# A change to a kernel

A Trainium2 kernel in Tile for eight cores. Each change is traced through the code before it is run; then its result is given, and at the end why.

## The inputs

From the reference program:

~~~python
D_MODEL = 1024
BATCH = 1
SEQ = 2048
DEPTH = 1
MIX_WIDTH = D_MODEL
GLA_WIDTH = MIX_WIDTH // 2
GMLP_WIDTH = MIX_WIDTH - GLA_WIDTH
GLA_HEADS = 4
GLA_DV = GLA_WIDTH // GLA_HEADS
GLA_DK = GLA_DV // 2
GLA_KEY_WIDTH = GLA_HEADS * GLA_DK
GLA_LOWRANK = 16
GLA_TAU = 16.0
GLA_CHUNK = 64
GMLP_GROUPS = 4
GMLP_GROUP_DIM = GMLP_WIDTH // GMLP_GROUPS
GMLP_CHUNK = 128
D_FF = int(math.ceil(8 * D_MODEL / 3 / 256) * 256)
EPS = 1e-6
PROJ_SIZES = [GLA_KEY_WIDTH, GLA_KEY_WIDTH, GLA_WIDTH, GLA_WIDTH,
              GLA_LOWRANK, GLA_LOWRANK, 2 * GMLP_WIDTH]
PROJ_WIDTH = sum(PROJ_SIZES)
PROJ_SPLITS = [int(v) for v in np.cumsum(PROJ_SIZES)[:-1]]
kernel_name = "hybrid_gla_gmlp_encoder_block"
_first_inputs = setup_float32
_narrow_inputs = setup_float32
~~~

The reference program's inputs, by name, type and shape, before any split over the cores:

~~~text
x: bfloat16 [1, 2048, 1024]
norm1_g: bfloat16 [1, 1024]
w_in: bfloat16 [1, 1024, 2592]
w_decay_f: bfloat16 [1, 16, 256]
b_decay_f: bfloat16 [1, 256]
w_decay_b: bfloat16 [1, 16, 256]
b_decay_b: bfloat16 [1, 256]
gla_norm_g: bfloat16 [1, 512]
gmlp_ln_g: bfloat16 [1, 512]
gmlp_ln_b: bfloat16 [1, 512]
w_spatial: bfloat16 [1, 4, 128, 128]
b_spatial: bfloat16 [1, 4, 128]
w_out: bfloat16 [1, 1024, 1024]
norm2_g: bfloat16 [1, 1024]
w_gate: bfloat16 [1, 1024, 2816]
w_up: bfloat16 [1, 1024, 2816]
w_down: bfloat16 [1, 2816, 1024]
final_norm_g: bfloat16 [1024]
~~~

## The kernel

This version passes the check below.

~~~python
import numpy as np
import ml_dtypes
from contextlib import ExitStack
from concourse import bass, mybir
from concourse.libnrt import (
    PhysicalAddress,
    get_dma_mask_from_physical,
    logical_to_physical_core_id,
)
BF = mybir.dt.bfloat16
F32 = mybir.dt.float32
U16 = mybir.dt.uint16
ACT = mybir.ActivationFunctionType
ALU = mybir.AluOpType
ENG = mybir.EngineType
EPS = 1e-6
NW = 18
def input_shard_spec():
    return {"x": (None, ("core_a", "core_b", "hbm"), None)}
def _core_tables():
    m = np.ones((8, 2, 8, 8), np.float32)
    v = np.zeros((8, 2, 8), np.float32)
    for r in range(8):
        for j in range(8):
            v[r, 0, j] = j < r
            v[r, 1, j] = j > r
            for i in range(8):
                m[r, 0, j, i] = not j < i < r
                m[r, 1, j, i] = not r < i < j
    return np.concatenate([m.reshape(8, 128), v.reshape(8, 16)], axis=1)
def _constants():
    s = np.arange(128)[:, None]
    t = np.arange(128)[None, :]
    mf = (s <= t) * 1.0 - (s <= 63)
    mb = (s >= t) * 1.0 - (s >= 64)
    kf = (s <= t) * 1.0
    kb = (s >= t) * 1.0
    one = np.ones(128)
    ex = np.zeros((128, 2, 2, 8))
    cm = [(s[:, 0] <= 63) * 1.0, (s[:, 0] >= 64) * 1.0]
    for d in range(2):
        near, far = (0, 1) if d == 0 else (1, 0)
        ex[:, near, d, near] += cm[d]
        ex[:, far, d, far] += cm[d]
        ex[:, near, d, far] += one
        ex[:, near, d, 2 + near] += one - cm[d]
        ex[:, far, d, 2 + near] += one
        ex[:, far, d, 2 + far] += one - cm[d]
        ex[:, near, d, 4] += one - cm[d]
        ex[:, far, d, 4] += cm[d]
        ex[:, :, d, 5] = 1.0
    return np.concatenate([mf, mb, kf, kb, ex.reshape(128, 32)], axis=1).astype(ml_dtypes.bfloat16)
def kernel(tc, ins, outs):
    nc = tc.nc
    out = outs[0]
    x = ins["x"]
    sy, act, dve, pe, pool = nc.sync, nc.scalar, nc.vector, nc.tensor, nc.gpsimd
    groups = [list(range(8))]
    table = nc.inline_tensor(_core_tables(), name="core_tables")
    consts = nc.inline_tensor(_constants(), name="consts")
    pid = nc.gpsimd.partition_id()
    with ExitStack() as es:
        es.enter_context(tc.manual_schedule(engines={ENG.PE, ENG.Activation, ENG.DVE, ENG.Pool, ENG.SP}))
        cst = es.enter_context(tc.sbuf_pool(name="cst", bufs=1))
        wp = es.enter_context(tc.sbuf_pool(name="wp", bufs=NW))
        wk = es.enter_context(tc.sbuf_pool(name="wk", bufs=1))
        rot = es.enter_context(tc.sbuf_pool(name="rot", bufs=3))
        ga_cm = tc.sbuf_pool(name="ga", bufs=1)
        ga = ga_cm.__enter__()
        ps = es.enter_context(tc.psum_pool(name="ps", bufs=6))
        psh = es.enter_context(tc.psum_pool(name="psh", bufs=2))
        def P(shape=(128, 512), dtype=F32, hold=False):
            pl = psh if hold else ps
            return pl.tile(list(shape), dtype, name="hold" if hold else "mm")
        xs = wk.tile([128, 2, 1024], BF, name="xs")
        warm = cst.tile([128, 512], BF, name="warm")
        dve.memset(warm[:], 0.0)
        cb = cst.tile([128, 544], BF, name="cb")
        gv_rows = cst.tile([8, 128], BF, name="gv_rows")
        gv_more = cst.tile([128, 128], BF, name="gv_more")
        wdec = cst.tile([97, 512], BF, name="wdec")
        dve.memset(wdec[:], 0.0)
        ident = cst.tile([128, 128], BF, name="ident")
        pool.dma_start(out=gv_rows[0:8, :], in_=ins["norm1_g"][:, :].rearrange("l (k p) -> (l k) p", p=128))
        pool.memset(ident[:], 1.0)
        pool.affine_select(out=ident[:], in_=ident[:], compare_op=ALU.is_equal, fill=0.0,
                           base=0, pattern=[[-1, 128]], channel_multiplier=1)
        for half in range(2):
            sy.dma_start(out=xs[:, 0, half * 512 : half * 512 + 512], in_=x[0, 0:128, half * 512 : half * 512 + 512])
        sy.dma_start(out=xs[:, 1, :], in_=x[0, 128:256, :])
        act.preload_act_table_set("natural_log_exp_and_others")
        w_in = ins["w_in"][0]
        def follow(ld, after):
            if after is not None:
                tc.add_manual_dep(ld.ins, after.ins.name, mybir.DependencyInfo(
                    mybir.DependencyClass.Sync, mybir.DependencyReason.DATA), reason="exchange first")
        def load_cols(w, c0, after=None):
            t = wp.tile([128, 8, 256], BF, name="w")
            follow(sy.dma_start(
                out=t[:], in_=w[:, c0 : c0 + 256].rearrange("(k p) n -> p k n", p=128)
            ), after)
            return t
        def load_wide(w, k0, c0, nk=4, nn=512, after=None):
            t = wp.tile([128, nk, nn], BF, name="w")
            follow(sy.dma_start(
                out=t[:],
                in_=w[k0 * 128 : (k0 + nk) * 128, c0 : c0 + nn].rearrange("(k p) n -> p k n", p=128),
            ), after)
            return t
        wv = []
        wlr = cst.tile([128, 8, 32], BF, name="wlr")
        for h in range(2):
            t = wp.tile([128, 4, 512], BF, name="w")
            wv.append(t)
            for k2 in range(2):
                r0 = 512 * h + 256 * k2
                sy.dma_start(out=t[:, 2 * k2 : 2 * k2 + 2, :],
                             in_=w_in[r0 : r0 + 256, 512:1024].rearrange("(k p) n -> p k n", p=128))
                if h == 0 and k2 == 1:
                    sy.dma_start(out=wlr[:], in_=w_in[:, 1536:1568].rearrange("(k p) n -> p k n", p=128))
        sy.dma_start(out=wdec[96:97, 0:256], in_=ins["b_decay_f"][:, :])
        sy.dma_start(out=wdec[96:97, 256:512], in_=ins["b_decay_b"][:, :])
        wkk = load_cols(w_in, 256)
        sy.dma_start(out=cb[:], in_=consts[:, :])
        wq = load_cols(w_in, 0)
        wsp = cst.tile([128, 4, 4, 32], BF, name="wsp")
        bsp = cst.tile([128, 512], BF, name="bsp")
        lnb = cst.tile([128, 512], BF, name="lnb")
        pool.dma_start(out=wdec[0:16, 0:256], in_=ins["w_decay_f"][0])
        pool.dma_start(out=wdec[16:32, 256:512], in_=ins["w_decay_b"][0])
        ex0 = ga.tile([128, 8], U16, name="ex0")
        ev0 = ga.tile([128, 8, 8], U16, name="ev0")
        ex = ga.tile([128, 512], U16, name="ex")
        ev = ga.tile([128, 8, 512], U16, name="ev")
        cx = ExitStack()
        cc = cx.enter_context(tc.collective(replica_groups=groups, sems=2, shared_outs=[ev0[:], ev[:]]))
        pool.memset(gv_more[:], 0.0)
        pool.dma_start(out=gv_more[0:8, :], in_=ins["norm2_g"][:, :].rearrange("l (k p) -> (l k) p", p=128))
        pool.dma_start(out=gv_more[8:12, :], in_=ins["gla_norm_g"][:, :].rearrange("l (k p) -> (l k) p", p=128))
        pool.dma_start(out=gv_more[12:16, :], in_=ins["gmlp_ln_g"][:, :].rearrange("l (k p) -> (l k) p", p=128))
        pool.dma_start(out=bsp[:], in_=ins["b_spatial"][:, :, :].rearrange("l g i -> l (g i)").to_broadcast([128, 512]))
        tab = cst.tile([128, 144], F32, name="tab")
        pool.dma_start(out=tab[:], in_=table[bass.ds(pid, 1), :].to_broadcast([128, 144]))
        wgv = [load_wide(w_in, 4 * h, 2080) for h in range(2)]
        for b in range(4):
            sy.dma_start(out=wsp[32 * b : 32 * b + 32].rearrange("p g b j -> p (g b) j"),
                         in_=ins["w_spatial"][0].rearrange("g (b i) j -> i (g b) j", i=32)[:, :, 32 * b : 32 * b + 32])
        pool.dma_start(out=lnb[:], in_=ins["gmlp_ln_b"][:, :].to_broadcast([128, 512]))
        dmat = [cb[:, 0:128], cb[:, 128:256]]
        msk = cb[:, 256:512].rearrange("p (d t) -> p d t", d=2)
        excol = cb[:, 512:544].rearrange("p (n d c) -> p n d c", n=2, d=2)
        onesb = cst.tile([128, 128], BF, name="onesb")
        dve.memset(onesb[:], 1.0)
        epst = cst.tile([128, 1], F32, name="epst")
        dve.memset(epst[:], EPS)
        lnq = cst.tile([128, 1], F32, name="lnq")
        dve.memset(lnq[:], float(np.log(0.125)))
        sameb = cst.tile([128, 32], BF, name="sameb")
        same = cst.tile([128, 4, 32], F32, name="same")
        mh = cst.tile([128, 1], F32, name="mh")
        dve.memset(mh[:], -0.5)
        mark = cst.tile([1, 1], F32, name="mark")
        lrT = cst.tile([97, 256], BF, name="lrT")
        dve.memset(lrT[96:97, :], 1.0)
        def same_tokens():
            dve.tensor_copy(sameb[:], ident[:, 0:32])
            for b in range(1, 4):
                dve.tensor_add(sameb[:], sameb[:], ident[:, 32 * b : 32 * b + 32])
            dve.tensor_copy(same[:], sameb[:].rearrange("p (o t) -> p o t", o=1).to_broadcast([128, 4, 32]))
        wps = P()
        def spin(n):
            for _ in range(n):
                pe.matmul(wps[:], warm[:, 0:128], warm[:], start=True, stop=True)
        spin(4)
        junk = wk.tile([128, 1024], BF, name="junk")
        lo, hi = slice(0, 512), slice(512, 1024)
        def sumsq_act(dst, src, cs):
            act.activation(junk[:, cs], src, ACT.Square, accum_out=dst)
        rs1 = wk.tile([128, 2], F32, name="rs1")
        dg1 = wk.tile([128, 2, 128], BF, name="dg1")
        for t in range(2):
            sumsq_act(rs1[:, t : t + 1], xs[:, t, :], slice(0, 1024))
        g1_ps = P((128, 8), BF)
        g1 = cst.tile([128, 8], BF, name="g1")
        hT = ga.tile([128, 8, 256], BF, name="hT")
        xT = wk.tile([128, 8, 256], BF, name="xT")
        tps = {}
        for t in range(2):
            ts = slice(t * 128, (t + 1) * 128)
            for half in range(2):
                pt = tps[t, half] = P((128, 4, 128), BF)
                for kk in range(4):
                    k = 4 * half + kk
                    pe.transpose(pt[:, kk, :], xs[:, t, k * 128 : (k + 1) * 128], ident[:])
                if (t, half) == (0, 0):
                    pe.transpose(g1_ps[:], gv_rows[0:8, :], ident[0:8, 0:8])
                    dve.tensor_copy(g1[:], g1_ps[:])
                ks = slice(4 * half, 4 * half + 4)
                dve.tensor_tensor(hT[:, ks, ts], pt[:],
                                  g1[:, ks].rearrange("p (k o) -> p k o", o=1).to_broadcast([128, 4, 128]), ALU.mult)
        act.activation(rs1[:], rs1[:], ACT.Ln, bias=epst[:], scale=1.0 / 1024)
        act.activation(rs1[:], rs1[:], ACT.Exp, scale=-0.5)
        for t in range(2):
            dve.tensor_scalar(dg1[:, t, :], ident[:], rs1[:, t : t + 1], None, ALU.mult)
        for g in range(1, 3):
            act.copy(wdec[32 * g : 32 * g + 32, :], wdec[0:32, :])
        for t in range(2):
            for half in range(2):
                act.copy(xT[:, 4 * half : 4 * half + 4, t * 128 : (t + 1) * 128], tps[t, half][:])
        def fm(pt, w, h, src=None, ks=range(8)):
            src = hN if src is None else src
            for k in ks:
                pe.matmul(pt[:, h, :], w[:, k, h * 128 : (h + 1) * 128], src[:, k, :],
                          start=k == 0, stop=k == 7)
        def tm(w2, t, pt, ks=range(8), src=None):
            src = hN if src is None else src
            for k in ks:
                pe.matmul(pt[:], src[:, k, t * 128 : (t + 1) * 128], w2[k // 4][:, k % 4, :],
                          start=k == 0, stop=k == 7)
            return pt
        v_ps = [P(hold=True) for _ in range(2)]
        for t in range(2):
            tm(wv, t, v_ps[t], range(4 - 2 * t), hT)
        lr_ps = P((96, 256))
        for k in range(8):
            pe.matmul(lr_ps[32 * (k % 3) : 32 * (k % 3) + 32, :], wlr[:, k, :], hT[:, k, :], start=k < 3, stop=k >= 5)
        rr = wk.tile([128, 256], BF, name="rr")
        r_ps = P((128, 256))
        for t in range(2):
            pe.matmul(r_ps[:, t * 128 : (t + 1) * 128], onesb[:], dg1[:, t, :], start=True, stop=True)
        tm(wv, 1, v_ps[1], range(2, 4), hT)
        dve.tensor_copy(rr[:], r_ps[:])
        dve.tensor_tensor(lrT[0:96, :], lr_ps[:], rr[0:96, :], ALU.mult)
        hN = ga.tile([128, 8, 256], BF, name="hN")
        for k in range(0, 8, 4):
            dve.tensor_tensor(hN[:, k : k + 4, :], hT[:, k : k + 4, :],
                              rr[:].rearrange("p (o t) -> p o t", o=1).to_broadcast([128, 4, 256]), ALU.mult)
        rr2 = rr[:].rearrange("p (o t) -> p o t", o=1).to_broadcast([128, 2, 256])
        tm(wv, 0, v_ps[0], range(4, 6), hT)
        tm(wv, 1, v_ps[1], range(4, 6), hT)
        z_ps = []
        for n in range(2):
            zt = P()
            pe.matmul(zt[:], lrT[:, n * 128 : (n + 1) * 128], wdec[:], start=True, stop=True)
            z_ps.append(zt)
        for t in range(2):
            tm(wv, t, v_ps[t], range(6, 8), hT)
        k_ps = P((128, 2, 256))
        for h in range(2):
            fm(k_ps, wkk, h, hT)
        q_ps = P((128, 2, 256))
        fm(q_ps, wq, 0)
        kr = ga.tile([128, 2, 256], BF, name="kr")
        qr = ga.tile([128, 2, 256], BF, name="qr")
        ab = ga.tile([128, 2, 512], F32, name="ab")
        la = ga.tile([128, 2, 512], BF, name="la")
        for n in range(2):
            act.activation(ab[:, n, :], z_ps[n][:], ACT.Abs)
        for n in range(2):
            act.activation(ab[:, n, :], ab[:, n, :], ACT.Exp, scale=-1.0)
        for n in range(2):
            act.activation(ab[:, n, :], ab[:, n, :], ACT.Ln, bias=1.0)
            dve.scalar_tensor_tensor(la[:, n, :], z_ps[n][:], 0.0, ab[:, n, :], ALU.min, ALU.subtract)
        dve.tensor_tensor(kr[:], k_ps[:], rr2, ALU.mult)
        xp_ps = P((128, 4, 8))
        cum = [P((128, 4, 128)) for _ in range(2)]
        for n in range(2):
            for dp in range(4):
                pe.matmul(cum[n][:, dp, :], la[:, n, dp * 128 : (dp + 1) * 128], dmat[dp // 2], start=True, stop=True)
            if n == 0:
                fm(q_ps, wq, 1, ks=range(4))
        for dp in range(4):
            for n in range(2):
                pe.matmul(xp_ps[:, dp, 0:6], la[:, n, dp * 128 : (dp + 1) * 128], excol[:, n, dp // 2, 0:6],
                          start=n == 0, stop=n == 1)
        fm(q_ps, wq, 1, ks=range(4, 8))
        e1 = ga.tile([128, 2, 512], BF, name="e1")
        e2 = ga.tile([128, 2, 512], BF, name="e2")
        ea = ga.tile([128, 4, 6], F32, name="ea")
        kt = ga.tile([128, 2, 4, 128], BF, name="kt")
        qt = ga.tile([128, 2, 4, 128], BF, name="qt")
        kct = ga.tile([128, 2, 4, 128], BF, name="kct")
        v_sb = ga.tile([128, 2, 512], BF, name="v_sb")
        def both_dirs(p, n):
            return p[:, :, n * 128 : (n + 1) * 128].rearrange("p (o r) t -> p o r t", o=1).to_broadcast([128, 2, 2, 128])
        def four(a):
            return a.rearrange("p (d r t) -> p d r t", d=2, r=2)
        act.mul(v_sb[:, 0, :], v_ps[0][:], rs1[:, 0:1])
        kp = [P((128, 4, 128), BF) for _ in range(2)]
        for n in range(2):
            act.activation(e2[:, n, :], cum[n][:].rearrange("p a t -> p (a t)"), ACT.Exp, scale=-1.0 / 16)
            dve.tensor_tensor(kt[:, n].rearrange("p (d r) t -> p d r t", d=2), both_dirs(kr, n),
                              four(e2[:, n, :]), ALU.mult)
        act.activation(ea[:], xp_ps[:, :, 0:6], ACT.Exp, scale=1.0 / 16)
        dve.tensor_copy(ex0[:].bitcast(F32), ea[:, :, 5:6].rearrange("p a o -> p (a o)"))
        inc0 = cc.remote_dma_broadcast_einops(ev0[:], ex0[:], remote_sem=cc.sems[0], repeat="R p f -> S p R f")
        cc.wait_inc(cc.sems[0], inc0, acquire=[ev0[:]])
        sent0 = pool.memset(mark[:], 0.0)
        tmp2 = ga.tile([128, 2, 8, 128], BF, name="tmp2")
        pool.memset(tmp2[:, :, 7, :], 0.0)
        wgu = [load_cols(w_in, 1568 + 256 * h, after=sent0) for h in range(2)]
        act.mul(v_sb[:, 1, :], v_ps[1][:], rs1[:, 1:2])
        for n in range(2):
            act.activation(e1[:, n, :], cum[n][:].rearrange("p a t -> p (a t)"), ACT.Exp, bias=lnq[:],
                           scale=1.0 / 16)
        dve.tensor_copy(qr[:], q_ps[:])
        gv_ps = [P()]
        tm(wgv, 0, gv_ps[0], range(4))
        for n in range(2):
            for dp in range(4):
                pe.transpose(kp[n][:, dp, :], kt[:, n, dp, :], ident[:])
            dve.tensor_copy(kct[:, n], kp[n][:])
        gvt = cst.tile([128, 16], F32, name="gvt")
        gvt_ps = P((128, 16))
        pe.matmul(gvt_ps[:], gv_more[:], ident[:, 0:16], start=True, stop=True)
        act.copy(gvt[:], gvt_ps[:])
        tm(wgv, 0, gv_ps[0], range(4, 6))
        for n in range(2):
            dve.tensor_tensor(qt[:, n].rearrange("p (d r) t -> p d r t", d=2), both_dirs(qr, n),
                              four(e1[:, n, :]), ALU.mult)
        st = []
        for n in range(2):
            s_ = P((128, 4, 128), hold=True)
            for dp in range(4):
                for hp in range(2):
                    h = 2 * (dp % 2) + hp
                    pe.matmul(s_[hp * 64 : hp * 64 + 64, dp, :], kct[:, n, dp, hp * 64 : hp * 64 + 64],
                              v_sb[:, n, h * 128 : (h + 1) * 128], start=True, stop=True)
            st.append(s_)
        tm(wgv, 0, gv_ps[0], range(6, 8))
        glah = cst.tile([128, 4], F32, name="glah")
        qg = cst.tile([128, 4, 128], F32, name="qg")
        wspT = cst.tile([128, 4, 128], BF, name="wspT")
        dve.transpose(wspT[:].rearrange("p g (b i) -> p g b i", b=4), wsp[:])
        gv_ps.append(P())
        tm(wgv, 1, gv_ps[1])
        sx = ga.tile([128, 4, 128], BF, name="sx")
        s0 = ga.tile([128, 4, 128], F32, name="s0")
        e3 = ex[:].bitcast(BF).rearrange("p (a v) -> p a v", v=128)
        for dp in range(4):
            act.mul(s0[:, dp, :], st[0][:, dp, :], ea[:, dp, 2:3])
            dve.scalar_tensor_tensor(e3[:, dp, :], st[1][:, dp, :], ea[:, dp, 3:4], s0[:, dp, :], ALU.mult, ALU.add)
        inc1 = cc.remote_dma_broadcast_einops(ev[:], ex[:], remote_sem=cc.sems[1], repeat="R p f -> S p R f")
        sent = pool.memset(mark[:], 0.0)
        act.preload_act_table_set("gelu_and_others")
        q_g = P((128, 4, 128))
        for g in range(4):
            pe.matmul(q_g[:, g, :], lnb[:, g * 128 : (g + 1) * 128], wspT[:, g, :], start=True, stop=True)
        qn = ga.tile([128, 4, 128], BF, name="qn")
        for dp in range(4):
            near = dp // 2
            pool.tensor_scalar(qn[:, dp, :], qt[:, near, dp, :], ea[:, dp, near : near + 1], None, ALU.mult)
        vn = ga.tile([128, 2, 512], BF, name="vn")
        z = [rot.tile([128, 512], BF, name="zg") for _ in range(2)]
        ba = rot.tile([128, 2, 2], F32, name="ba")
        rv = rot.tile([128, 2], F32, name="rv")
        def gate_stats(t):
            act.activation(z[t][:], gv_ps[t][:], ACT.Gelu)
        def gate_moments(t):
            bs = rot.tile([128, 6], F32, name="bs")
            dve.bn_stats(bs[:], z[t][:])
            dve.bn_aggr(ba[:, t, :], bs[:])
            if t == 1:
                pool.tensor_scalar(rv[:], ba[:, :, 1], EPS, None, ALU.add)
                pool.tensor_tensor(rv[:], rv[:], mh[:].to_broadcast([128, 2]), ALU.pow)
        def gate_norm(t):
            dve.tensor_scalar(vn[:, t, :], z[t][:], ba[:, t, 0:1], rv[:, t : t + 1], ALU.subtract, ALU.mult)
        w_out = ins["w_out"][0]
        whg = [load_cols(w_in, 1024 + 256 * h, after=sent) for h in range(2)]
        wo = {}
        for c in (2, 3, 0, 1):
            wo[c] = load_wide(w_out, 2 * c, 0, nk=2, nn=1024, after=sent)
        evb = ev0[:].bitcast(F32)
        wt = ga.tile([128, 4, 8, 8], F32, name="wt")
        wj = ga.tile([128, 4, 8], F32, name="wj")
        for dp in range(4):
            d = dp // 2
            dve.tensor_tensor(
                wt[:, dp, :, :],
                evb[:, :, dp : dp + 1].rearrange("p i o -> p o i").to_broadcast([128, 8, 8]),
                tab[:, d * 64 : (d + 1) * 64].rearrange("p (j i) -> p j i", i=8), ALU.max)
        for w in (4, 2, 1):
            dve.tensor_tensor(wt[:, :, :, 0:w], wt[:, :, :, 0:w], wt[:, :, :, w : 2 * w], ALU.mult)
        for d in range(2):
            dve.tensor_tensor(wj[:, 2 * d : 2 * d + 2, :], wt[:, 2 * d : 2 * d + 2, :, 0],
                              tab[:, 128 + 8 * d : 136 + 8 * d].rearrange("p (o j) -> p o j", o=1).to_broadcast([128, 2, 8]),
                              ALU.mult)
        for t in range(2):
            gate_stats(t)
        for t in range(2):
            gate_moments(t)
        dve.tensor_tensor(qg[:].rearrange("p g i -> p (g i)"), q_g[:].rearrange("p g i -> p (g i)"), bsp[:], ALU.add)
        act.mul(glah[:], gvt[:, 8:12], 0.5)
        for dp in range(4):
            act.mul(sx[:, dp, :], st[dp // 2][:, dp, :], ea[:, dp, 4:5])
        sin = ga.tile([128, 4, 128], BF, name="sin")
        def weigh_act(dp):
            for j in range(1, 8):
                act.mul(tmp2[:, dp - 2, j - 1, :], ev[:, j, dp * 128 : (dp + 1) * 128].bitcast(BF), wj[:, dp, j : j + 1])
        def add_dve(dp):
            t = tmp2[:, dp - 2]
            dve.tensor_tensor(t[:, 0:4, :], t[:, 0:4, :], t[:, 4:8, :], ALU.add)
            dve.tensor_tensor(t[:, 0:2, :], t[:, 0:2, :], t[:, 2:4, :], ALU.add)
            dve.tensor_tensor(sin[:, dp, :], t[:, 0, :], t[:, 1, :], ALU.add)
        tmp = ga.tile([128, 7, 128], F32, name="tmp")
        def fold_pool(dp):
            pool.tensor_tensor(tmp[:], ev[:, 0:7, dp * 128 : (dp + 1) * 128].bitcast(BF),
                               wj[:, dp, 0:7].rearrange("p (j o) -> p j o", o=1).to_broadcast([128, 7, 128]), ALU.mult)
            pool.tensor_tensor(tmp[:, 0:3, :], tmp[:, 0:3, :], tmp[:, 3:6, :], ALU.add)
            for j in (1, 2):
                pool.tensor_tensor(tmp[:, 0, :], tmp[:, 0, :], tmp[:, j, :], ALU.add)
            pool.tensor_tensor(sin[:, dp, :], tmp[:, 0, :], tmp[:, 6, :], ALU.add)
        cc.wait_inc(cc.sems[1], inc1, acquire=[ev[:]])
        cx.close()
        weigh_act(2)
        for dp in range(2):
            fold_pool(dp)
        pr = {}
        for n in range(2):
            scs = [P((128, 2, 2, 128)) for _ in range(2)]
            for d in range(2):
                for r in range(2):
                    for hp in range(2):
                        pp = slice(hp * 64, hp * 64 + 64)
                        dp = 2 * d + r
                        pe.matmul(scs[hp][:, d, r, :], kt[pp, n, dp, :], qt[pp, n, dp, :], start=True, stop=True)
            for hp in range(2):
                p2 = rot.tile([128, 2, 2, 128], BF, name="p2")
                dve.tensor_tensor(p2[:], scs[hp][:],
                                  msk.rearrange("p d (o t) -> p d o t", o=1).to_broadcast([128, 2, 2, 128]), ALU.mult)
                p_ = ga.tile([128, 2, 128], BF, name=f"pr{n}{hp}")
                dve.tensor_tensor(p_[:], p2[:, 0], p2[:, 1], ALU.add)
                pr[n, hp] = p_
            if n == 0:
                for t in range(2):
                    gate_norm(t)
        uT = ga.tile([128, 4, 256], BF, name="uT")
        u_ps = [P((128, 2, 256)) for _ in range(2)]
        for h in range(2):
            for i in range(2):
                fm(u_ps[h], wgu[h], i)
        for h in range(2):
            act.activation(uT[:, 2 * h : 2 * h + 2, :], u_ps[h][:], ACT.Gelu)
        add_dve(2)
        weigh_act(3)
        sg = ga.tile([128, 4, 256], BF, name="sg")
        sgh = ga.tile([128, 4, 256], BF, name="sgh")
        yT = wk.tile([128, 8, 256], BF, name="yT")
        def spatial():
            sps = [P((128, 2, 2, 128)) for _ in range(2)]
            for g in range(4):
                for t in range(2):
                    pe.matmul(sps[g // 2][:, g % 2, t, :], vn[:, t, g * 128 : (g + 1) * 128], wspT[:, g, :],
                              start=True, stop=True)
            sbs = []
            for g in range(5):
                if g < 4:
                    sb = rot.tile([128, 2, 128], BF, name="sb")
                    dve.scalar_tensor_tensor(sb[:], sps[g // 2][:, g % 2], gvt[:, 12 + g : 13 + g],
                                             qg[:, g : g + 1, :].to_broadcast([128, 2, 128]), ALU.mult, ALU.add)
                    sbs.append(sb)
                if g > 0:
                    dve.tensor_tensor(yT[:, 3 + g, :], sbs[g - 1][:].rearrange("p t i -> p (t i)"),
                                      uT[:, g - 1, :], ALU.mult)
        hg_ps = []
        for h in range(2):
            pt = P((128, 2, 256))
            for i in range(2):
                fm(pt, whg[h], i)
            if h == 0:
                spatial()
            th = rot.tile([128, 2, 256], F32, name="th")
            act.activation(th[:], pt[:], ACT.Tanh, scale=0.5)
            for r in range(2):
                gh = glah[:, 2 * h + r : 2 * h + r + 1]
                if h == 0:
                    act.activation(sgh[:, r, :], th[:, r, :], ACT.Identity, bias=gh, scale=gh)
                else:
                    pool.tensor_scalar(sgh[:, 2 + r, :], th[:, r, :], gh, gh, ALU.mult, ALU.add)
            hg_ps.append(pt)
        wg = ins["w_gate"][0]
        wu = ins["w_up"][0]
        wd = ins["w_down"][0]
        oT = [P((128, 2, 256), hold=True) for _ in range(2)]
        for h in range(4):
            o = oT[h % 2][:, h // 2, :]
            vs = slice(h * 128, (h + 1) * 128)
            for n in range(2):
                pe.matmul(o[:, n * 128 : (n + 1) * 128], v_sb[:, n, vs], pr[n, h % 2][:, h // 2, :],
                          start=(h < 2 and n == 0), stop=False)
        wo_ps = {}
        def wout(b, ks, ffs=range(2)):
            if b not in wo_ps:
                wo_ps[b] = P((128, 2, 256))
            for ff in ffs:
                f = 2 * b + ff
                for k in ks:
                    pe.matmul(wo_ps[b][:, ff, :], wo[k // 2][:, k % 2, f * 128 : (f + 1) * 128], yT[:, k, :],
                              start=(k == 4 and ff == 0), stop=(k == 3 and ff == 1))
        y_b = (4, 5, 6, 7)
        snf = ga.tile([128, 4, 128], BF, name="snf")
        for dp in (2, 0, 1, 3):
            if dp == 1:
                add_dve(3)
            far = 1 - dp // 2
            dve.scalar_tensor_tensor(snf[:, dp, :], sin[:, dp, :], ea[:, dp, far : far + 1],
                                     sx[:, dp, :], ALU.mult, ALU.add)
        dve.tensor_tensor(sg[:, 0:2, :], sgh[:, 0:2, :], hg_ps[0][:], ALU.mult)
        act.preload_act_table_set("natural_log_exp_and_others")
        dve.tensor_tensor(sg[:, 2:4, :], sgh[:, 2:4, :], pt[:], ALU.mult)
        wout(0, y_b)
        wout(1, y_b, (0,))
        wout(1, y_b[:1], (1,))
        for dp, n in ((2, 1), (0, 0), (2, 0), (0, 1), (1, 0), (3, 1), (1, 1), (3, 0)):
            for hp in range(2):
                pp = slice(hp * 64, hp * 64 + 64)
                lhs, rhs = (sin, qn[pp, dp, :]) if n == dp // 2 else (snf, qt[pp, n, dp, :])
                pe.matmul(oT[hp][:, dp % 2, n * 128 : (n + 1) * 128], lhs[pp, dp, :], rhs,
                          start=False, stop=(dp, n) == (3, 0))
        wout(1, y_b[1:], (1,))
        wout(2, y_b[:3], (0,))
        osq = ga.tile([128, 2, 512], BF, name="osq")
        rb = ga.tile([128, 2, 512], F32, name="rb")
        rbb = ga.tile([128, 2, 512], BF, name="rbb")
        on = ga.tile([128, 2, 512], BF, name="on")
        for i in range(2):
            act.activation(osq[:, i, :], oT[i][:].rearrange("p r t -> p (r t)"), ACT.Square)
            dve.tensor_tensor(on[:, i, :].rearrange("p (r t) -> p r t", r=2), oT[i][:], sg[:, i:4:2, :], ALU.mult)
        for i in range(2):
            sp = P()
            pe.matmul(sp[:], onesb[:], osq[:, i, :], start=True, stop=True)
            if i == 0:
                wout(2, y_b[3:], (0,))
                wout(2, y_b, (1,))
            else:
                wout(3, y_b)
            cuts = [slice(256 * r, 256 * r + 256) for r in range(2)] if i == 0 else [slice(0, 512)]
            for cs in cuts:
                act.activation(rb[:, i, cs], sp[:, cs], ACT.Ln, bias=epst[:], scale=1.0 / 128)
            for cs in cuts:
                act.activation(rbb[:, i, cs], rb[:, i, cs], ACT.Exp, scale=-0.5)
            for cs in cuts:
                dve.tensor_tensor(yT[:, i + cs.start // 128 : i + cs.stop // 128 : 2, :],
                                  on[:, i, cs].rearrange("p (r t) -> p r t", t=256),
                                  rbb[:, i, cs].rearrange("p (r t) -> p r t", t=256), ALU.mult)
        x2T = wk.tile([128, 8, 256], BF, name="x2T")
        h2T = wk.tile([128, 8, 256], BF, name="h2T")
        xsq = xs[:].rearrange("p a (b c) -> p (a b) c", c=256)
        rr_2 = wk.tile([128, 256], F32, name="rr_2")
        def scale(f):
            dve.tensor_scalar(h2T[:, f, :], x2T[:, f, :], gvt[:, f : f + 1], None, ALU.mult)
        def residual(b):
            fs = slice(2 * b, 2 * b + 2)
            dve.tensor_tensor(x2T[:, fs, :], wo_ps[b][:], xT[:, fs, :], ALU.add)
            for f in {0: (0,), 1: (1, 2, 3)}.get(b, (2 * b, 2 * b + 1)):
                scale(f)
            act.activation(xsq[:, fs, :], x2T[:, fs, :], ACT.Square)
        for b in range(3):
            wout(b, (0, 2))
        for b in range(3):
            wout(b, (1, 3))
            residual(b)
        wout(3, (0, 2, 1, 3))
        residual(3)
        ga_cm.__exit__(None, None, None)
        fb = es.enter_context(tc.sbuf_pool(name="fb", bufs=1, reuse_waits="tile"))
        nu = 8
        rcv = [fb.tile([128, 8, 256], BF, name=f"rcv{i}") for i in range(nu)]
        cc = es.enter_context(tc.collective(replica_groups=groups, sems=nu, shared_outs=[r_[:] for r_ in rcv]))
        aT = fb.tile([128, 22, 256], BF, name="aT")
        xb = fb.tile([128, nu, 8, 32], BF, name="xb")
        sets = (range(0, 4), range(4, nu))
        xm = [fb.tile([128, 4, len(cs), 2, 32], BF, name=f"xm{i}") for i, cs in enumerate(sets)]
        def blocks(i, b, q):
            return (xm[i][32 * q : 32 * q + 32, b],
                    xb[32 * b : 32 * b + 32, sets[i].start : sets[i].stop, 2 * q : 2 * q + 2, :])
        def across(i, eng):
            for r in range(1, 4):
                for q in range(4):
                    dst, src = blocks(i, (q + r) % 4, q)
                    eng.dma_start(out=dst, in_=src)
        def within(i):
            for q in range(4):
                dve.tensor_copy(*blocks(i, q, q))
        def gate_up(cg, cu, h, pt, ks=range(8)):
            for i, w in enumerate((cg, cu)):
                for k in ks:
                    pe.matmul(pt[:, i, :], w[:, k, h * 128 : (h + 1) * 128], h2T[:, k, :],
                              start=(k == 0 and i == 0), stop=(k == 7 and i == 1))
            return pt
        def swiglu(pt, m):
            sgl = rot.tile([128, 2, 256], F32, name="sgl")
            dve.tensor_tensor(sgl[:, 0, :], pt[:, 0, :], rr_2[:], ALU.mult)
            act.activation(sgl[:, 1, :], sgl[:, 0, :], ACT.Silu)
            dve.tensor_tensor(sgl[:, 1, :], sgl[:, 1, :], rr_2[:], ALU.mult)
            dve.tensor_tensor(aT[:, m, :], pt[:, 1, :], sgl[:, 1, :], ALU.mult)
        ffn_w = []
        for c in range(11):
            ffn_w.append((load_cols(wg, 256 * c), load_cols(wu, 256 * c)))
            if c == 0:
                continue
            if c == 1:
                cg, cu = ffn_w[0]
                second = ffn_w[1]
                third = P((128, 2, 256))
                first = [P((128, 2, 256)) for _ in range(2)]
                for ks in (range(4), range(4, 6), range(6, 8)):
                    for h in range(2):
                        gate_up(cg, cu, h, first[h], ks)
                for w in (4, 2, 1):
                    dve.tensor_tensor(xsq[:, 0:w, :], xsq[:, 0:w, :], xsq[:, w : 2 * w, :], ALU.add)
                gate_up(*second, 0, third, range(8))
                ssq = P((128, 256))
                pe.matmul(ssq[:], onesb[:], xsq[:, 0, :], start=True, stop=True)
                act.activation(rr_2[:], ssq[:], ACT.Ln, bias=epst[:], scale=1.0 / 1024)
                act.activation(rr_2[:], rr_2[:], ACT.Exp, scale=-0.5)
                act.preload_act_table_set("silu_and_others")
                for h in range(2):
                    swiglu(first[h], h)
            for t in {2: (0, 1), 3: (2, 3), 4: (4,), 5: (5,), 6: (6, 7)}.get(c, ()):
                dve.transpose(xb[:, t], x2T[:, :, 32 * t : 32 * t + 32])
            if c == 3:
                across(0, pool)
            if c in (7, 8):
                within(c - 7)
            if c == 9:
                same_tokens()
            for h in range(2):
                swiglu(third if (c, h) == (1, 0) else gate_up(*ffn_w[c], h, P((128, 2, 256))), 2 * c + h)
        wdc = [load_wide(wd, 2 * c, 0, nk=2, nn=1024) for c in range(11)]
        fin = ins["final_norm_g"][:].rearrange("(o n) -> o n", o=1)
        gain = fb.tile([128, 256], BF, name="gain")
        for q in range(4):
            sy.dma_start(out=gain[32 * q : 32 * q + 32, :], in_=fin[:, 256 * q : 256 * q + 256].to_broadcast([32, 256]))
        across(1, sy)
        act.preload_act_table_set("sqrt_and_others")
        def x2_tokens(ui):
            return xm[ui // 4][:, :, ui % 4].rearrange("p b k j -> p k b j")
        def by_block(y):
            return y.rearrange("p (k b j) -> p k b j", b=4, j=32)
        early = (6, 7)
        un_ps = {ui: P((128, 256), hold=True) for ui in early}
        at = [0] * nu
        def advance(ui, to):
            ks = range(at[ui], to)
            at[ui] = to
            if ui not in un_ps:
                un_ps[ui] = P((128, 256))
            ts = slice(32 * ui, 32 * ui + 32)
            for k in ks:
                for q in range(4):
                    o = un_ps[ui][32 * q : 32 * q + 32, :]
                    pe.matmul(o, aT[:, k, ts], wdc[k // 2][:, k % 2, q * 256 : q * 256 + 256],
                              start=k == 0, stop=k == 21 or ui in early and k == 0,
                              skip_group_check=ui in early and k > 0)
        for k in range(16):
            for ui in range(2):
                advance(ui, k + 1)
        ahead = [((1, 22), (2, 5)), ((2, 21),), ((3, 17), (6, 1)), ((4, 14), (7, 1)), ((5, 12),), ((6, 12),), ((7, 8),)]
        for ui in range(nu):
            last = ui == nu - 1
            x3 = fb.tile([128, 256], BF if ui in early else F32, name=f"x3{ui}")
            ss = fb.tile([128, 1], F32, name=f"ss{ui}")
            rs = fb.tile([128, 1], F32, name=f"rs{ui}")
            res = rcv[ui][:, 0, :]
            advance(ui, 22)
            y = un_ps[ui][:]
            if ui not in early:
                dve.tensor_tensor(by_block(x3[:]), by_block(y), x2_tokens(ui), ALU.add)
                y = x3[:]
            sumsq_act(ss[:], y, slice(0, 256))
            if not last:
                lo = fb.tile([128, 1], BF, name=f"lo{ui}")
                hi = ss[:].bitcast(BF)[:, 1:2]
                dve.tensor_tensor(lo[:], ss[:], hi, ALU.subtract)
            dve.tensor_tensor(x3[:], y, gain[:], ALU.mult)
            sp = P((128, 1))
            if last:
                pe.matmul(sp[:], same[:].rearrange("p b t -> p (b t)").bitcast(mybir.dt.float32r),
                          ss[:].bitcast(mybir.dt.float32r), start=True, stop=True)
            else:
                for step in ahead[ui]:
                    advance(*step)
                for i, part in enumerate((hi, lo[:])):
                    for q in range(4):
                        pe.matmul(sp[32 * q : 32 * q + 32, :], sameb[:], part, start=i == 0, stop=i == 1)
            act.activation(rs[:], sp[:], ACT.Sqrt, bias=epst[:], scale=1.0 / 1024)
            dve.reciprocal(rs[:], rs[:])
            dve.tensor_scalar(res, x3[:], rs[:], None, ALU.mult)
            if ui + 4 in early:
                y = un_ps[ui + 4][:]
                dve.tensor_tensor(by_block(y), by_block(y), x2_tokens(ui + 4), ALU.add)
            rows = out[0].rearrange("(r t) (q c) -> q t r c", r=8, q=4)[:, 32 * ui : 32 * ui + 32]
            for arm in tc.SwitchCoreId([ENG.Pool, ENG.SP], n=128):
                rank = arm.logical % 8
                if rank == 0:
                    lanes = 0
                    for r in range(1, 8):
                        sp_ = logical_to_physical_core_id(arm.logical + r, arm.node_id_4, trn_type="TRN2")
                        lanes += bin(get_dma_mask_from_physical(sp_, arm.pa.phys)).count("1")
                    cc.wait_entry_barrier(synchronizes=[rcv[ui][:]])
                    cc.wait_inc(cc.sems[ui], lanes, acquire=[rcv[ui][:]])
                    for q in range(4):
                        sy.dma_start(out=rows[q], in_=rcv[ui][32 * q : 32 * q + 32, :, :])
                else:
                    if last:
                        for u in range(nu - 1):
                            pool.memset(rcv[u][0:1, 0, 0:1], 0.0)
                    dst = logical_to_physical_core_id(arm.logical - rank, arm.node_id_4, trn_type="TRN2")
                    pa = PhysicalAddress.from_phys(dst, node_id=arm.node_id_4)
                    cc.remote_dma(rcv[ui][:, rank, :], res, remote_sem=cc.sems[ui],
                                  pid=pa.pnc, routing_id=pa.rid,
                                  dma_engine_mask=get_dma_mask_from_physical(arm.pa.phys, dst))
~~~

## The check

Each version is built for the chip and then run in the instruction-level simulator with its race detector on. The run must end, and the outputs must be finite and agree with the reference within bounds. A version can fail by a data race, a semaphore race, a deadlock, NaN or inf, wrong values, a read of memory that it has not written, or a refusal by the build. The simulator fills memory that was never written with NaN and refuses most reads of bytes that still belong to an earlier tile. Tile gives a tile its slot at its first write; tiles of one tag take their slots in the order in which the code first writes them, while other ready work may be reordered; a deadlock over slots is found when the kernel is built.

## Change 1, to the kernel above

~~~diff
--- before.py
+++ after.py
@@ -9,6 +9,7 @@
 )
 BF = mybir.dt.bfloat16
 F32 = mybir.dt.float32
+F32R = mybir.dt.float32r
 U16 = mybir.dt.uint16
 ACT = mybir.ActivationFunctionType
 ALU = mybir.AluOpType
@@ -166,7 +167,7 @@
             dve.tensor_copy(sameb[:], ident[:, 0:32])
             for b in range(1, 4):
                 dve.tensor_add(sameb[:], sameb[:], ident[:, 32 * b : 32 * b + 32])
-            dve.tensor_copy(same[:], sameb[:].rearrange("p (o t) -> p o t", o=1).to_broadcast([128, 4, 32]))
+            dve.tensor_copy(same[:].bitcast(F32R), sameb[:].rearrange("p (o t) -> p o t", o=1).to_broadcast([128, 4, 32]))
         wps = P()
         def spin(n):
             for _ in range(n):
@@ -660,7 +661,7 @@
         for ui in range(nu):
             last = ui == nu - 1
             x3 = fb.tile([128, 256], BF if ui in early else F32, name=f"x3{ui}")
-            ss = fb.tile([128, 1], F32, name=f"ss{ui}")
+            ss = fb.tile([128, 2 if last else 1], F32, name=f"ss{ui}")
             rs = fb.tile([128, 1], F32, name=f"rs{ui}")
             res = rcv[ui][:, 0, :]
             advance(ui, 22)
@@ -668,23 +669,27 @@
             if ui not in early:
                 dve.tensor_tensor(by_block(x3[:]), by_block(y), x2_tokens(ui), ALU.add)
                 y = x3[:]
-            sumsq_act(ss[:], y, slice(0, 256))
+            if last:
+                pool.memset(ss[:, 1:2], 0.0)
+                sumsq_act(ss[:, 0:1].bitcast(F32R), y, slice(0, 256))
+            else:
+                sumsq_act(ss[:], y, slice(0, 256))
             if not last:
                 lo = fb.tile([128, 1], BF, name=f"lo{ui}")
                 hi = ss[:].bitcast(BF)[:, 1:2]
                 dve.tensor_tensor(lo[:], ss[:], hi, ALU.subtract)
             dve.tensor_tensor(x3[:], y, gain[:], ALU.mult)
-            sp = P((128, 1))
+            sp = P((128, 2))
             if last:
-                pe.matmul(sp[:], same[:].rearrange("p b t -> p (b t)").bitcast(mybir.dt.float32r),
-                          ss[:].bitcast(mybir.dt.float32r), start=True, stop=True)
+                pe.matmul(sp[:], same[:].rearrange("p b t -> p (b t)").bitcast(F32R),
+                          ss[:].bitcast(F32R), start=True, stop=True)
             else:
                 for step in ahead[ui]:
                     advance(*step)
                 for i, part in enumerate((hi, lo[:])):
                     for q in range(4):
-                        pe.matmul(sp[32 * q : 32 * q + 32, :], sameb[:], part, start=i == 0, stop=i == 1)
-            act.activation(rs[:], sp[:], ACT.Sqrt, bias=epst[:], scale=1.0 / 1024)
+                        pe.matmul(sp[32 * q : 32 * q + 32, 0:1], sameb[:], part, start=i == 0, stop=i == 1)
+            act.activation(rs[:], sp[:, 0:1], ACT.Sqrt, bias=epst[:], scale=1.0 / 1024)
             dve.reciprocal(rs[:], rs[:])
             dve.tensor_scalar(res, x3[:], rs[:], None, ALU.mult)
             if ui + 4 in early:
~~~

### Trace

1. Hunks in order.
 - A name `F32R = mybir.dt.float32r` is added.
 - In `same_tokens`, the copy into `same` now writes through `same[:].bitcast(F32R)`.
 - `ss` has 2 columns when `last`, otherwise 1; pool `fb`, tag `ss7` for the last unit.
 - For the last unit, `pool.memset(ss[:, 1:2], 0.0)` is added, and `sumsq_act` writes `ss[:, 0:1].bitcast(F32R)`.
 - `sp` goes from `(128, 1)` to `(128, 2)` in tag `mm`. The last matmul now fills both columns, the split matmuls target `sp[32*q:32*q+32, 0:1]`, and the square root reads `sp[:, 0:1]`.

2. Names. `F32R` is at module level and used inside `kernel` and its closures. The former spelling `mybir.dt.float32r` was the same object, so nothing is left undefined. In the non-last path `hi` and `lo` are still set before `enumerate((hi, lo[:]))`, and the last unit takes the other branch. This closes on those lines.

3. Shape of `same`. It is `[128, 4, 32]` F32, and a bitcast between 4-byte types keeps that shape. The source is `sameb` as `[128, 1, 32]` broadcast to `[128, 4, 32]`. Each row of `sameb` is one row of four stacked 32-identities, so every value is 0 or 1 and survives any rounding. The only reader is the last matmul, again as F32R. `same_tokens()` runs at `c == 9` on DVE, long before unit 7. VectorE writing a 4-byte element into SBUF breaks no stated placement rule.

4. Trips of the last loop.
 - `ui = 0`: `last` is False, and `ss0` is `[128, 1]`. `sumsq_act(ss[:], ...)` fills it. `ss[:].bitcast(BF)[:, 1:2]` is the upper half of one word, as before.
 - `ui = 4`: the same, with `x34` in F32.
 - `ui = 6`: `early`, so `x36` is BF and `y` stays in PSUM; `ss6` is still one column.
 - `ui = 7`: `early`, `x37` is BF, and `y = un_ps[7]`. That PSUM tile got its residual in the `ui = 3` trip, where `ui + 4 in early`. `ss7` is `[128, 2]`.

5. Is every byte of `ss7` written before the matmul reads it? The reader is `ss[:].bitcast(F32R)`, `[128, 2]`. Column 0 comes from the Square's `accum_out`, and column 1 from `pool.memset(ss[:, 1:2], 0.0)`. The two writes are disjoint, and each precedes the matmul in the code, so PE receives a wait on ACT and a wait on Pool from Tile's dependency tracking. No NaN enters column 1.

6. Operand legality at the matmul. lhsT is `[128, 128]`, the moving operand is `[128, 2]`, and the output is `[128, 2]` fp32 in one bank. Widths are inside 512, and all starts are multiples of 4 bytes. Column 1 of the result is zero and is never read.

7. Could the build object that column 1 was written as F32 while it is read as float32r? The original fed both operands from plain F32 writers into the same float32r bitcasts and built, so a rule on unrounded producers of that kind would have stopped that version as well. Zero has no bits to lose, so its value is exact either way.

8. Could the build object to `accum_out` in float32r? A low-precision check concerns narrow accumulators. Here the output is a 4-byte type in SBUF. The Trainium skill says the ScalarE page's accumulator adds fp32 results along the free dimension, and does not say which output dtypes a builder admits. This remains a residual doubt, with no printed line showing a refusal.

9. Numerical effect. If float32r rounds the sum, the relative error is that of a shortened mantissa on a partial sum of squares over 256 elements. The square root halves it, and the output is BF. The matmul already consumed this sum as float32r. Wrong values do not follow.

10. `sp` for the other units. With `ui = 0`, four quadrant matmuls with `hi` carry `start`, then four with `lo` add. Each `start` clears bits only in its own quadrant of the bank, per the Trainium skill's PSUM page, and the four outputs sit in four quadrants. The columns match: write `0:1`, read `sp[:, 0:1]`. Column 1 stays unwritten and unread. A tile of 8 bytes per partition still takes one bank, so tag `mm` keeps its six slots.

11. Does the Pool memset create a cycle? Its neighbours on Pool are the arms of `SwitchCoreId` for `ui = 6` before it and for `ui = 7` after it, and Pool is in the manual schedule. On a sending rank, the `ui = 6` arm issues a remote DMA of `res`, which needs DVE's unit-6 result. That result depends on unit-6 work in PE, ACT and DVE, none of which waits for the later memset.

12. On rank 0 the `ui = 6` arm contains `cc.wait_inc(cc.sems[ui], lanes, ...)`. Which engine carries that wait is not shown. If it is Pool, the memset is held until seven peers deliver unit 6, and rank 0's last matmul is held with it. Do the peers need rank 0's unit 7? Their unit-6 sends need only their own results and the entry barrier, which the `ui = 0` arm of rank 0 has already met. Thus the cost is time, and the chain ends.

13. A Pool instruction now sits between two switches, and PE waits for it, which was not so before. Pool's arms differ by rank: the sender path issues `cc.remote_dma`, the receiver path only waits and leaves the output DMA to `sy`. The wait's semaphore value must come out alike on every arm. Tile generates those semaphores, and the printed lines contain no hand-made count for this one, so no mismatch is shown.

14. Reuse of memory. `fb` takes over the space of `ga`, with `reuse_waits="tile"`. The first write of `ss7` is now Pool's rather than ACT's, so the reuse wait attaches there. The old readers finished far earlier, before the FFN. Column 0's write by ACT follows the slot's first write in code order. Growth is 4 bytes at most before padding, and a rough sum for the `fb` phase leaves over 15 KiB of the usable SBUF.

15. Correction to step 5's scope: the memset and the Square touch different 4-byte words of one partition row, so no order between them is needed for correctness. The later `pool.memset(rcv[u]...)` touches other tiles.

16. Weighing. No certain fault emerges. The riskiest new access is the PE read of `ss7` column 1 behind a Pool write placed between two switches; it is closed by `pool.memset(ss[:, 1:2], 0.0)` standing before the matmul that names the whole tile. The remaining doubts are a builder rule on float32r as an accumulator output, then semaphore handling across the arms. The forecast is a pass.

Verdict before the run: it passes the check (chance of passing: 77 in 100).

### Result

The version was refused by the build.

~~~text
ValueError: Not accumulating in float32! This might be a precision bug. Fix or silence `with nc.allow_low_precision(reason=...):`
~~~

## Trying a fix

The message refuses an accumulation whose destination is not float32. It prints neither a line nor an engine. The change adds one such destination: in the trip ui = 7, `sumsq_act(ss[:, 0:1].bitcast(F32R), y, slice(0, 256))` hands a float32r view to `accum_out=dst` of the Square. Before the change every `sumsq_act` received an F32 tile. Step 8 named this doubt but left it open; its point that the type has 4 bytes does not help, because the message asks for float32 itself. The repair here sums 256 squares in F32 and rounds once afterwards into column 0. `rs` is an F32 `[128, 1]` tile that nothing uses before the square root, so it can hold the sum without new space. The bitcast in `same_tokens` is a plain copy and accumulates nothing.

~~~diff
--- before.py
+++ after.py
@@ -672,5 +672,6 @@
             if last:
                 pool.memset(ss[:, 1:2], 0.0)
-                sumsq_act(ss[:, 0:1].bitcast(F32R), y, slice(0, 256))
+                sumsq_act(rs[:], y, slice(0, 256))
+                dve.tensor_copy(ss[:, 0:1].bitcast(F32R), rs[:])
             else:
                 sumsq_act(ss[:], y, slice(0, 256))
~~~

The Square now accumulates into plain F32, and float32r appears only as the output of a VectorE copy, the form that `same_tokens` already uses. The matmul waits for the copy and for the Pool memset; the square root overwrites `rs` only after the matmul, hence after the copy read it. No tile is added. What remains is a second fault hidden behind the refusal, at the two-column matmul or the Pool memset between switches, and neither looks likely. Chance of passing: 88 in 100.

The patched version passed the check.

The run confirms that an F32 accumulator followed by a copy into column 0 passes; it was not on a chip. The patch cures the fault for the check and keeps the change's two columns. It gives up the Square's direct write into `ss`: a DVE copy now stands before the matmul. "float32r appears only as the output of a VectorE copy" is too narrow: the last matmul still reads both operands as `F32R`.

## Why change 1 failed

The rule comes from the message: an activation's `accum_out` whose type is not float32 is refused, unless `nc.allow_low_precision(reason=...)` surrounds it. What protected these lines before the change is that `ss` was handed to `accum_out` as plain F32, and float32r appeared only in the bitcasts of the matmul's operands, where nothing is accumulated into that type.

On a chip. The build refuses this version, so no program exists and nothing reaches a chip.

The trace in hindsight. Step 8 went wrong. It asked the right question of the accumulator output, then assumed that a low-precision check "concerns narrow accumulators" and that a 4-byte type escapes it. The diff turned an `accum_out` that was plain F32 into F32R with no `allow_low_precision` around it. That was visible before the run and deserved the first rank; step 16 left it as a residual doubt.

Step 12 left open who carries `cc.wait_inc`: by default the call executes nothing and holds no engine; later accesses to the buffers in `acquire=` wait. The added memset touches `ss`, outside that list, so the possible delay in step 12 does not arise from this call. Step 13's demand that the semaphore value come out alike on every arm is also wrong: arms may announce different totals, and the join pads the smaller ones up to the largest, for which a dependent after the join waits.

The patched version kept the Pool memset, the two-column matmul and the float32r copy into `same`, and passed, so none of these hid a second fault for the check.

To carry over. When a change retypes the output of an accumulating instruction such as `accum_out`, test the new dtype against float32 itself rather than against its byte width, and look for an `allow_low_precision` block around the call.
